# A change to a kernel

A Trainium2 kernel in raw Bass. Each change is traced through the code before it is run; then its result is given, and at the end why.

## The inputs

From the reference program:

~~~python
D_MODEL = 2048
BATCH = 1
SEQ = 256
DEPTH = 2
HEAD_DIM = 128
MIX_WIDTH = 2048
Q_BLOCK = 128
ROPE_THETA = 10000.0
EPS = 1e-6
MASKED = -1e30
FORCED = 1e9
NSA_HEADS = 8
NSA_KV_GROUPS = 2
NSA_CMP_LEN = 32
NSA_CMP_STRIDE = 16
NSA_CMP_HIDDEN = 256
NSA_SEL_LEN = 64
NSA_SEL_TOPN = 16
NSA_WINDOW = 512
DIFF_HEADS = 4
DIFF_QK_DIM = 64
DIFF_V_DIM = 128
DSA_HEADS = 12
DSA_KV_HEADS = 4
IDX_HEADS = 16
IDX_DIM = 64
DSA_TOPK_MAX = 256
MEM_HEADS = 4
MEM_LEN = 256
EVEN_SPLITS = (
    NSA_HEADS * HEAD_DIM,
    6 * NSA_KV_GROUPS * HEAD_DIM,
    NSA_HEADS * 3,
    NSA_HEADS * HEAD_DIM,
    DIFF_HEADS * 2 * DIFF_QK_DIM,
    DIFF_HEADS * 2 * DIFF_QK_DIM,
    DIFF_HEADS * DIFF_V_DIM,
    DIFF_HEADS * DIFF_V_DIM,
    MEM_HEADS * HEAD_DIM,
    MEM_HEADS * HEAD_DIM,
)
EVEN_IN = sum(EVEN_SPLITS)
ODD_IN = sum(ODD_SPLITS)
DEPTH_2 = 1
POOL_WIDTH = 1024
POOL_WINDOWS = (2, 4, 8, 16)
POOL_GROUPS = len(POOL_WINDOWS)
POOL_GROUP = POOL_WIDTH // POOL_GROUPS
def setup_inputs(seed=0):
    out = dict(first_inputs(seed))
    for name, value in second_inputs(seed + 1).items():
        if name != "x":
            out[name + "_2"] = value
    return out
def setup_inputs(seed=0):
    import zlib
    import numpy as np
    out = dict(_drawn_inputs(seed))
    spreads = {}
    factors = {'norm_gain': 3.049,
     'mem_norm_gain': 8.0,
     'mem_qk_gain': 8.0,
     'nsa_qk_gain': 8.0,
     'diff_qk_gain': 5.539,
     'diff_lambda': 7.103,
     'diff_subln_gain': 6.381,
     'dsa_qk_gain': 8.0,
     'g_mix_2': 4.806,
     'g_cross_2': 8.0,
     'g_mem_2': 8.0,
     'g_ffn_2': 64.0,
     'g_final_2': 7.839}
    for name, (base, spread) in spreads.items():
        noise = np.random.default_rng([zlib.crc32(name.encode()), seed]).standard_normal(out[name].shape)
        drawn = base * np.exp(spread * noise) if base else spread * noise
        out[name] = __import__('jax').numpy.asarray(drawn.astype(out[name].dtype))
    for name, factor in factors.items():
        out[name] = (out[name] * factor).astype(out[name].dtype)
    return out
~~~

## The kernel

This version passes the check below. Parts that the changes do not touch are left out, as marked.

~~~python
import math
from contextlib import ExitStack
import concourse.bass as bass
from concourse import mybir
import numpy as np
F32 = mybir.dt.float32
F32R = mybir.dt.float32r
BF16 = mybir.dt.bfloat16
I32 = mybir.dt.int32
U32 = mybir.dt.uint32
ALU = mybir.AluOpType
ACT = mybir.ActivationFunctionType
AX = mybir.AxisListType.X
P = 128
D = 2048
S = 256
NT = S // P
KC = D // P
DH = 128
# ... lines 20 to 22 left out
RAW = 4
COLS = 512
STEP_GZ, STEP_CI = 352, 368
N_CMP, CMP_STRIDE, CMP_LEN, CMP_HID = 15, 16, 32, 256
E1 = 128
# ... lines 28 to 70 left out
        self.src, self.shape = src, shape
# ... lines 72 to 75 left out
def build_in(nc, A, out, ctx):
    def sb(name, shape, dt=F32):
        return ctx.enter_context(nc.sbuf_tensor(name, shape, dt))
    def sem(name):
        return ctx.enter_context(nc.semaphore(name))
    ps = ctx.enter_context(nc.psum_tensor("ps", [P, 8, 512], F32))
# ... lines 82 to 85 left out
    raw = sb("raw", [P, RAW, 2048])
    w_hi = sb("w_hi", [P, 2, 2048], F32R)
    w_lo = sb("w_lo", [P, 2, 2048], F32R)
    c_hi = sb("c_hi", [P, 2, S], F32R)
    c_lo = sb("c_lo", [P, 2, S], F32R)
# ... lines 91 to 98 left out
    def W(off, *shape):
        n = int(np.prod(shape))
        assert off + n <= WORK, (off, shape)
        v = work[:, off:off + n]
        if len(shape) == 2:
            v = v.rearrange("p (a b) -> p a b", a=shape[0])
        elif len(shape) == 3:
            v = v.rearrange("p (a b c) -> p a b c", a=shape[0], b=shape[1])
        return v
    landed = [sem(f"landed{s}") for s in range(RAW)]
    hi_done = sem("hi_done")
    lo_done = sem("lo_done")
    item_used = sem("item_used")
# ... lines 112 to 140 left out
    rel_used = sem("rel_used")
    const_in = sem("const_in")
    mem_in = sem("mem_in")
    mem_half = sem("mem_half")
    late_in = sem("late_in")
    bank_done = sem("bank_done")
# ... lines 147 to 153 stand in the diff
    x_in = sem("x_in")
    fin_in = sem("fin_in")
    fin_sum = sem("fin_sum")
    fin_var = sem("fin_var")
    fin_sd = sem("fin_sd")
    dve_out = sem("dve_out")
# ... lines 160 to 162 left out
    gelu_done = sem("gelu_done")
# ... lines 164 to 173 left out
    hv_ready = sem("hv_ready")
# ... lines 175 to 177 left out
    flushed = sem("flushed")
    gate_ready = sem("gate_ready")
    gate_used = sem("gate_used")
    c_hi_done = sem("c_hi_done")
    c_lo_done = sem("c_lo_done")
# ... lines 183 to 188 left out
        def __init__(self, w, c0, c1, dst, step=COLS, order=(0, 1, 2, 3)):
# ... lines 190 to 280 left out
    QTR = 32
    PARTS = E1 // QTR
    order = [("U", 0), ("U", 1)]
    for q in range(PARTS):
        order.append(("V", q))
        if q + 2 < PARTS:
# ... lines 287 to 294 stand in the diff
            self.first, self.blocks, self.split = len(turn_counts) - 1, blocks, split
            for b, (_, outs) in enumerate(blocks):
                a, d = turn_counts[-1]
                n = len(outs)
                if split:
                    turn_counts.append((a + n, d + n))
                elif (self.first + b) % 2 == 0 and not dve_only:
# ... lines 302 to 311 left out
    def row_turn(src, gain, quarters=(0, 1, 2, 3), shift=0):
# ... lines 313 to 317 left out
        return Turn(blocks, split=True)
    units = []
    class Attention:
        def __init__(self, us, aside=False, spare=False):
# ... lines 322 to 324 left out
            self.rework = us[0]["kind"] in ("diff", "dilated")
            self.depth = 2 if self.rework or not aside else 1
            for n, u in enumerate(us, self.first):
                u["bank"], u["banks"] = (4 + n % 2, 2) if aside or spare else ((4, 5, 2, 3)[n % 4], 4)
# ... lines 329 to 381 left out
    ROPE_C = W(23952, 256)
# ... lines 383 to 424 left out
    plan["ad"] = Attention(plain_units(
        8, lambda h: DQT[:, h], lambda h: DKT[:, h],
        lambda h: (lambda c_: D_PROJ[:, c_, 3072 + h * DH:3072 + (h + 1) * DH]),
        lambda t, h: Y[:, t, h * DH:(h + 2) * DH], mask=mask2, causal_keys=True, kind="dilated"), aside=True)
# ... lines 429 to 440 left out
    TG = 8
    STEPS = S // TG
    CTS = [W(QTR * S * q, QTR, S) for q in range(2)]
    E1T = W(19936, S)
    E2T = W(20192, S)
    GT = W(20448, S)
# ... lines 447 to 458 stand in the diff
    V16 = W(12288, NT, 16, 16)
    I16F = W(12800, NT, 16, 16)
    CAND = W(13312, 8, 256)
    SC16 = W(15360, NT, 8, 16)
    CI16F = W(15616, NT, 8, 16)
# ... lines 464 to 471 left out
    plan["keys"] = Turn([([KEYS[:, t, 0] for t in range(NT)] + [KEYS[:, t, 1] for t in range(NT)],
                          [(W(19936, 2 * S), (0, P), (0, 2 * S), None)]),
                         ([KEYS[:, t, 2] for t in range(NT)], [(GT, (0, P), (0, S), None)])])
    mk_kept = nc.dram_tensor("mk_kept", (P, 4, S), F32, kind="Internal").ap()
    mv_kept = nc.dram_tensor("mv_kept", (P, NT, 512), F32, kind="Internal").ap()
# ... lines 477 to 484 left out
    def _(sp):
        for c, landing in ((0, mem_half), (D // 2, mem_in)):
            for t in range(NT):
                sp.dma_start(Y[:, t, c:c + D // 2], A["mem"][t * P:(t + 1) * P, c:c + D // 2]).then_inc(landing, 16)
        for n in range(n_static):
            it = items[n]
            if n == 0:
                sp.wait_ge(mem_half, 32)
            if n == 2:
                sp.wait_ge(mem_in, 32)
            if n >= RAW:
                sp.wait_ge(lo_done, n - RAW + 1)
            dst = raw[:, n % RAW, 0:it.size]
            sp.dma_start(dst, it.src).then_inc(landed[n % RAW], 16)
            if n == RAW - 1:
                for t in range(NT):
                    sp.dma_start(x[:, t], A["x"][0, t * P:(t + 1) * P]).then_inc(x_in, 16)
        uu = A["w_u_t"]
# ... lines 503 to 517 stand in the diff
                    sp.dma_start(raw[:, s], src[bass.ds(4 * i + (q * QTR + s), 1)].rearrange("a p c -> p (a c)")
                                 ).then_inc(landed[s], 16)
        for t in range(NT):
            sp.wait_ge(dve_out, t + 1)
            sp.dma_start(out[0, t * P:(t + 1) * P, 1024:2048], x[:, t, 1024:2048]).then_inc(out_done, 16)
# ... lines 523 to 533 left out
    class Steps:
        def __init__(self, eng, s):
            self.eng, self.s, self.n, self.phase = eng, s, 0, 0
            self.sq = 0
            self.pairs = 0
            self.hands = 0
        def done(self, ins):
            self.n += 1
            ins.then_inc(self.s, 1)
            self.eng.wait_ge(self.s, self.n)
        def meet(self):
            self.arrive()
            self.wait_all()
        def arrive(self):
            self.phase += 1
            self.eng.drain().then_inc(over, 1)
# ... lines 550 to 560 left out
        def pair_at(self, slot):
            self.pairs += 1
            self.eng.drain().then_inc(both, 1)
            yield from self.until(slot)
            self.eng.wait_ge(both, 2 * self.pairs)
        def pair(self):
            self.pairs += 1
            self.eng.drain().then_inc(both, 1)
            self.eng.wait_ge(both, 2 * self.pairs)
        def hand(self):
            self.eng.drain().then_inc(handed, 1)
# ... lines 572 to 583 left out
    def _(pe):
        st = Steps(pe, None)
# ... lines 586 to 608 left out
        def gemm(g, side=None, turned=None, turning=None):
            n_full = sum(w == g.step for w in g.widths)
            def group(i, q, width, turned=None, turning=None, order=(0, 1, 2, 3)):
                par = (g.first + q) % 2
                for j in range(4):
                    if turned:
                        pe.wait_ge(turn_dve, turn_counts[plan[turned].first + 2 * j + 2][1])
                    pe.wait_ge(lo_done, 4 * i + (4 * g.first + j + 1))
                    n = 4 * g.first + j
                    for k in range(4):
                        c = 4 * order[j] + k
                        for t in range(NT):
                            o = ps[:, 2 * par + t, 0:width]
                            hi, lo = hT_hi[:, c, t * P:(t + 1) * P], hT_lo[:, c, t * P:(t + 1) * P]
                            wh = w_hi[:, j % 2, k * width:(k + 1) * width]
                            wl = w_lo[:, j % 2, k * width:(k + 1) * width]
# ... lines 625 to 627 left out
                    mm.then_inc(item_used, 1)
# ... lines 629 to 639 left out
            pairs = n_full // 2 if n_full >= 4 and side is None and not turned and not turning else 0
# ... lines 641 to 655 left out
        def out_part(g, p, rows=None, ahead=0, turning=None, side=None):
# ... lines 657 to 660 left out
            for m, (j, c, begins, ends) in enumerate(steps):
# ... lines 662 to 670 left out
                for k in range(4):
                    for t in range(NT):
                        o = ps[:, 2 * ((g.first + n_sum) % 2) + t, :]
                        hi, lo = hT_hi[:, 4 * j + k, t * P:(t + 1) * P], hT_lo[:, 4 * j + k, t * P:(t + 1) * P]
                        wh, wl = w_hi[:, n % 2, k * COLS:(k + 1) * COLS], w_lo[:, n % 2, k * COLS:(k + 1) * COLS]
# ... lines 676 to 703 left out
        def scores(n):
# ... lines 705 to 708 left out
            for i in range(2):
                o = ps[:, u["bank"], i * w:(i + 1) * w]
                if u["mask"] is not None:
                    pe.matmul(o, identb[:], u["mask"][:, u["tile"], 0:w], start=(i == 0), stop=False,
                              skip_group_check=True)
                    mm = pe.matmul(o, u["q"][i], u["k"][i][:, 0:w], start=False, stop=True, skip_group_check=True)
                else:
                    mm = pe.matmul(o, u["q"][i], u["k"][i][:, 0:w], start=(i == 0), stop=True,
                                   skip_group_check=True)
# ... lines 718 to 788 left out
        def cmp_gemm(side):
            for j in range(2):
                pe.wait_ge(evac_act, cmp_act0 - 1 + j)
                pe.wait_ge(evac_dve, cmp_dve0 - 1 + j)
                for q in range(4):
# ... lines 794 to 796 left out
                    for l in range(8):
# ... lines 798 to 801 left out
                        first, last = q + l == 0, q == 3 and l == 7
# ... lines 803 to 807 left out
        def first_side():
# ... lines 809 to 813 left out
            yield from turn_steps(plan["raw"])
# ... lines 815 to 826 left out
            for j in range(2):
                for g in range(2):
                    for c in range(2):
                        mm = pe.matmul(ps[0:N_CMP, 7, (2 * j + g) * P:(2 * j + g + 1) * P],
                                       CHT[:, j, c, g * 16:g * 16 + N_CMP], W2[:, j, c], start=(c == 0), stop=(c == 1),
                                       skip_group_check=True)
# ... lines 833 to 959 left out
        out_part(g_out2, 1, rows="y2", ahead=2, turning=("mem2", (3, 5, 6)))
# ... lines 961 to 973 left out
        for j in range(4):
            n = 4 * co_first + j
            pe.wait_ge(lo_done, n + 1)
            for t in range(NT):
# ... lines 978 to 980 left out
                for k in range(4):
                    hi, lo = hT_hi[:, k, t * P:(t + 1) * P], hT_lo[:, k, t * P:(t + 1) * P]
                    wh, wl = w_hi[:, n % 2, k * 512:(k + 1) * 512], w_lo[:, n % 2, k * 512:(k + 1) * 512]
# ... lines 984 to 986 left out
            mm.then_inc(item_used, 1)
# ... lines 988 to 1008 left out
        for g in range(4):
# ... lines 1010 to 1012 left out
            for j in range(4):
                n = 4 * (pq_first + g) + j
                pe.wait_ge(lo_done, n + 1)
                if g == 0:
                    pe.wait_ge(turn_dve, turn_counts[plan["x4"].first + 2 * j + 2][1])
                for k in range(4):
                    for c in range(4):
# ... lines 1020 to 1022 left out
                        last = j == 3 and k == 3
                        kc = 4 * j + k
                        pe.matmul(o, w_hi[:, n % 2, a:a + P], hT_hi[:, kc], start=first, stop=False,
                                  skip_group_check=True)
                        pe.matmul(o, w_hi[:, n % 2, a:a + P], hT_lo[:, kc], start=False, stop=False,
                                  skip_group_check=True)
                        mm = pe.matmul(o, w_lo[:, n % 2, a:a + P], hT_hi[:, kc], start=False, stop=last,
                                       skip_group_check=True)
                mm.then_inc(item_used, 1)
# ... lines 1032 to 1039 left out
        def activations(i, s, q):
            pe.wait_ge(lo_done, 4 * i + (u_first[q] + s + 1))
            if q > 0:
                pe.wait_ge(sums_done, 4 * i + ((q - 1) * QTR + s + 1))
                for k0 in range(0, KC, 2):
                    for k in (k0, k0 + 1):
                        pe.matmul(ps[:, s % 2, :], w_hi[:, s % 2, k * P:(k + 1) * P],
                                  hT[:, k].rearrange("p n t -> p (n t)"), start=(k == 0), stop=False,
                                  skip_group_check=True)
                    for k in (k0, k0 + 1):
                        mm = pe.matmul(ps[:, s % 2, 0:S], w_lo[:, s % 2, k * P:(k + 1) * P], hT_hi[:, k], start=False,
                                       stop=(k == KC - 1), skip_group_check=True)
                mm.then_inc(item_used, 1)
                return
            pe.wait_ge(gelu_done, 4 * i + (s + 1))
            o = ps[:, s % 2, 0:S]
            for k in range(KC):
                wh, wl = w_hi[:, s % 2, k * P:(k + 1) * P], w_lo[:, s % 2, k * P:(k + 1) * P]
                pe.matmul(o, wh, hT_hi[:, k], start=(k == 0), stop=False)
# ... lines 1059 to 1079 stand in the diff
                ch, cl = c_hi[:, s % 2, t * P:(t + 1) * P], c_lo[:, s % 2, t * P:(t + 1) * P]
# ... lines 1081 to 1111 stand in the diff
                activations(i, s, 0)
        st.take()
        turn(plan["keys"])
        pe.drain().then_inc(gate_ready, 2)
# ... lines 1116 to 1132 stand in the diff
                for s in range(RAW):
# ... lines 1134 to 1145 stand in the diff
    ANG_R, ANG_CS = W(18528, NT, 2, 16), W(19648 + 32, NT, 2, 16)
    def sm(a, n=1):
        return small[:, a:a + n]
    def hv(ap, h):
        return ap.rearrange("p (h d) -> p h d", h=h)
    def head_jobs(t, c0, n, dh, g, scale=1.0, rope=True, step=None):
        step = step or n
        return [(t[:, tile, c0 + h * dh:c0 + (h + step) * dh], step, dh, g, scale, rope, tile)
                for h in range(0, n, step) for tile in range(NT)]
# ... lines 1155 to 1160 left out
    J_aq = head_jobs(A_PROJ, 0, 8, DH, 0, SCALE, step=4)
    J_cmp = [(KCN[0:N_CMP], 2, DH, 1, 1.0, True, "cmp")]
    ROPE_A = W(24240, NT, 256)
    J_c = head_jobs(C_PROJ, 0, 12, DH, 0, SCALE, step=6) + head_jobs(C_PROJ, 1536, 4, DH, 1)
# ... lines 1165 to 1169 left out
    def _(act):
        st = Steps(act, act_step)
# ... lines 1172 to 1179 left out
        def split(q, s, size):
            if not isinstance(q, int) or 4 * q + s >= 2:
                act.wait_ge(item_used, 4 * q + (s - 1))
            act.wait_ge(landed[s], 16 * q + 16)
            act.activation(w_hi[:, s % 2, 0:size], raw[:, s, 0:size], ACT.Copy).then_inc(hi_done, 1)
# ... lines 1185 to 1189 left out
        def ahead(n, last=False):
# ... lines 1191 to 1201 left out
        def gemm(g, side=None, turned=None, turning=None, rows=None):
            def evac(i):
                if g.adds:
                    return
                act.wait_ge(item_used, 4 * (g.first + i) + 4)
# ... lines 1207 to 1209 left out
                act.activation(dst, ps[:, 2 * par, 0:w], ACT.Copy, scale=sm(NR)).then_inc(evac_act, 1)
# ... lines 1211 to 1224 left out
        def out_part(g, p, rows=None, fore=0, turning=None, side=None):
# ... lines 1226 to 1249 left out
        def turn_steps(T):
            for b, (srcs, outs) in enumerate(T.blocks):
# ... lines 1252 to 1257 left out
                elif n % 2 == 0:
                    act.wait_ge(turn_ready, n + 1)
                    for dst, (r0, r1), (c0, c1), scale in outs:
# ... lines 1261 to 1263 left out
                        act.activation(dst, src, ACT.Copy, scale=scale or 1.0).then_inc(turn_act, 1)
# ... lines 1265 to 1380 left out
            yield from turn_steps(plan["raw"])
# ... lines 1382 to 1624 left out
        out_part(g_out2, 1, rows="y2", fore=2, turning=("mem2", (3, 5, 6)))
# ... lines 1626 to 1666 left out
        def pq_evac(g):
            act.wait_ge(item_used, 4 * (pq_first + g) + 4)
            act.activation(PQT[:, 4 * g:4 * g + 2], ps[:, 2 * (g % 2), :].rearrange("p (a t) -> p a t", a=2),
                           ACT.Copy).then_inc(evac_act, 1)
        def take_scores(g):
            act.wait_ge(key_ready, 2 * g + 1)
            act.activation(SC[:, 0, 4 * g:4 * g + 4], ps[:, 4 + 2 * g % 4, :].rearrange("p (a t) -> p a t", a=4),
                           ACT.Copy).then_inc(key_act, 1)
# ... lines 1675 to 1687 left out
        act.drain().then_inc(gelu_done, 2)
        st.meet()
        def activate(i, s, q):
            c = CTS[q % 2][:, bass.ds(4 * i + s, 1)].rearrange("p a t -> p (a t)")
            if q > 0:
                act.wait_ge(sums_done, 4 * i + ((q - 1) * QTR + s + 3))
                act.activation(c, c, ACT.Gelu_apprx_tanh).then_inc(gelu_done, 1)
                return
            act.wait_ge(item_used, 4 * i + (u_first[q] + s + 1))
# ... lines 1697 to 1707 stand in the diff
                    act.activation(SC16, SC16, ACT.Exp)
# ... lines 1709 to 1718 stand in the diff
        LOOPS = QTR // RAW
        settle()
# ... lines 1721 to 1774 stand in the diff
        act.activation(sm(144), sm(145), ACT.Sqrt)
        for t in range(NT):
            for b in range(4 * t, 4 * t + 4):
                act.wait_ge(fin_add, b + 1)
                act.activation(W(512 * b, 512), x[:, t, (b % 4) * 512:(b % 4 + 1) * 512], ACT.Square,
# ... lines 1780 to 1782 left out
        for t in range(NT):
            act.wait_ge(fin_r, t + 1)
            act.wait_ge(fin_mul, 2 * t + 2)
            act.activation(x[:, t, 0:1024], XG[:, t], ACT.Copy, scale=sm(136 + t)).then_inc(act_out, 1)
# ... lines 1787 to 1798 left out
    def _(dve):
        st = Steps(dve, dve_step)
        done = st.done
# ... lines 1802 to 1804 left out
        def split(q, s, size):
            dve.wait_ge(hi_done, 4 * q + (s + 1))
            dve.tensor_tensor(w_lo[:, s % 2, 0:size], raw[:, s, 0:size], w_hi[:, s % 2, 0:size].bitcast(F32),
                              ALU.subtract).then_inc(lo_done, 1)
# ... lines 1809 to 1813 left out
        def ahead(n, last=False):
# ... lines 1815 to 1825 left out
        def gemm(g, side=None, turned=None, turning=None, normed=False):
            def evac(i):
                dve.wait_ge(item_used, 4 * (g.first + i) + 4)
                par, w = (g.first + i) % 2, g.widths[i]
                if g.adds:
                    for t in range(NT):
                        xs = x[:, t, i * g.step:i * g.step + w]
# ... lines 1833 to 1851 left out
        def out_part(g, p, rows=None, fore=0, turning=None, side=None):
            first, sum0, steps = g.part(p)
            n_sum = sum0
            def evac(m):
                dve.wait_ge(item_used, first + m + 1)
                for t in range(NT):
                    xs = x[:, t, steps[m][1] * COLS:(steps[m][1] + 1) * COLS]
# ... lines 1859 to 1874 left out
        def norm_part(slot, short):
            if slot == (1 if short else 3):
                norms[0] += 1
                dve.wait_ge(norm_sum, 2 * norms[0])
                dve.tensor_scalar(sm(NSUM, 2), sm(NSUM, 2), 1.0 / D, EPS, ALU.mult, ALU.add).then_inc(norm_var, 1)
# ... lines 1880 to 1886 left out
        def turn_steps(T):
            for b, (srcs, outs) in enumerate(T.blocks):
                n = T.first + b
                if T.split:
                    for m, (hi, lo, (c0, c1), gain) in enumerate(outs):
                        dve.wait_ge(turn_act, turn_counts[n + 1][0])
                        src = ps[:, 4 + n % 4, c0:c1]
                        if gain is None:
                            dve.tensor_tensor(lo, src, hi.bitcast(F32), ALU.subtract).then_inc(turn_dve, 1)
# ... lines 1896 to 1921 left out
                    dve.tensor_reduce(sm(NEG + 2 * (n % 4), 2), hv(ps[:, units[n]["bank"], 0:2 * w], 2), AX, ALU.max,
                                      negate=True).then_inc(m_ready, 1)
# ... lines 1924 to 1970 left out
        def rotate_steps(src, dst, n, dh, C, Sn, r=None, rows=P, ta=TA, tb=TB_):
# ... lines 1972 to 2104 left out
            yield from turn_steps(plan["raw"])
# ... lines 2106 to 2394 left out
        out_part(g_out2, 1, rows="y2", fore=2, turning=("mem2", (3, 5, 6)))
# ... lines 2396 to 2408 left out
        for j in range(4):
            ahead(4 * co_first + j, j == 3)
            dve.wait_ge(item_used, 4 * co_first + j + 1)
            for t in range(NT):
                xs = x[:, t, j * 512:(j + 1) * 512]
# ... lines 2414 to 2418 left out
        dve.tensor_scalar(sm(NSUM, 2), sm(NSUM, 2), 1.0 / D, EPS, ALU.mult, ALU.add).then_inc(norm_var, 1)
# ... lines 2420 to 2431 left out
        def pq_evac(g):
            dve.wait_ge(item_used, 4 * (pq_first + g) + 4)
# ... lines 2434 to 2495 left out
        for g in range(4):
            for j in range(4):
# ... lines 2498 to 2506 left out
                elif g > 1 or j > 2 and g > 0:
# ... lines 2508 to 2512 left out
        LOOPS = QTR // RAW
        def u_split(i, s, q):
            split(i + (u_first[q] // 4 + (s + 2) // 4), (s + 2) % 4, 2048)
        settle()
        spent = 0.0
        for n in range(QTR - 2):
            u_split(n // 4, n % 4, 0)
# ... lines 2520 to 2524 left out
        u_split(LOOPS - 1, RAW - 2, 0)
        st.pair()
        for t in range(NT):
            done(dve.tensor_reduce(MXK[:, t], SC16[:, t], AX, ALU.add))
            done(dve.reciprocal(MXK[:, t], MXK[:, t]))
            done(dve.tensor_tensor(hv(KEYS[:, t, 2], 8), SC16[:, t], MXK[:, t].unsqueeze(2).broadcast_to([P, 8, 16]),
                                   ALU.mult))
        st.hand()
        dve.drain().then_inc(sums_done, 1)
        turn(plan["keys"])
# ... lines 2535 to 2659 stand in the diff
            done(dve.tensor_reduce(sm(136 + t), sm(128 + 4 * t, 4), AX, ALU.add))
            dve.tensor_scalar(sm(136 + t), sm(136 + t), 1.0 / D, EPS, ALU.mult, ALU.add).then_inc(fin_var, 1)
        def inverse(t):
            dve.wait_ge(fin_sd, t + 1)
            dve.reciprocal(sm(136 + t), sm(138 + t)).then_inc(fin_r, 1)
# ... lines 2665 to 2686 left out
    rows = [a.pop("mem_norm_gain")[None], a.pop("norm_gain")] + [
        a.pop(k) for k in ("g_mix_2", "g_mem_2", "g_cross_2", "g_ffn_2")]
# ... lines 2689 to 2695 left out
    def cut(w, step=COLS):
        rows, width = w.shape
# ... lines 2698 to 2707 left out
    for c0, c1, step in ((EM, EVEN_IN, COLS), (EB, EM, COLS), (EA_KV, EA_G, COLS), (0, EA_KV, COLS), (EA_G, EB, STEP_GZ)):
        a[f"even_w.{c0}"] = cut(w[:, c0:c1], step)
    w = a.pop("odd_w_in")[0]
    for c0, c1, step in ((OM, ODD_IN, COLS), (OI, OZ, STEP_CI), (0, OI, COLS), (OZ, OM, COLS)):
# ... lines 2712 to 2729 left out
~~~

## The check

Each version is built for the chip and then run in the instruction-level simulator with its race detector on. The run must end, and the outputs must be finite and agree with the reference within bounds. A version can fail by a data race, a semaphore race, a deadlock, NaN or inf, wrong values, a read of memory that it has not written, or a refusal by the build. The simulator fills memory that was never written with NaN and refuses most reads of bytes that still belong to an earlier tile.

## Change 1, to the kernel above

~~~diff
--- before.py
+++ after.py
@@ -147,7 +147,10 @@
     quarter_sq = sem("quarter_sq")
     rows_act = sem("rows_act")
     rows_dve = sem("rows_dve")
-    c_used = sem("c_used")
+    kept = sem("kept")
+    gates_out = sem("gates_out")
+    gates_in = sem("gates_in")
+    weighed = sem("weighed")
     fin_add = sem("fin_add")
     fin_mul = sem("fin_mul")
     fin_r = sem("fin_r")
@@ -287,8 +290,8 @@
             order.append(("U", q + 2))
     u_first = [n_static + QTR * order.index(("U", q)) for q in range(PARTS)]
     v_first = [n_static + QTR * order.index(("V", q)) for q in range(PARTS)]
-    HALVED, HLOOPS = PARTS - 2, QTR // RAW // 2
-    c_first = [QTR * (q + (q > HALVED)) for q in range(PARTS)]
+    LASTU = PARTS - 2
+    c_first = [QTR * q for q in range(PARTS)]
     turn_counts = [(0, 0)]
     class Turn:
         def __init__(self, blocks, split=False, dve_only=False):
@@ -447,12 +450,18 @@
     IOTA = W(20704, P)
     def WB(off, *shape):
         return W(off, int(np.prod(shape)) // 2).bitcast(BF16)
-    hot_r = WB(16384, 2, TG, P).rearrange("p (b t r) -> p b t r", b=2, t=TG)
-    hot_e = WB(17408, 2, TG, QTR).rearrange("p (b t e) -> p b t e", b=2, t=TG)
-    hot_g = WB(17664, 2, 3, TG, QTR).rearrange("p (b n t e) -> p b n t e", b=2, n=3, t=TG)
-    GATES = WB(18432, 3, S).rearrange("p (n t) -> p n t", n=3)
-    E1B, E2B, IOTA_B = WB(18816, S), WB(18944, S), WB(19072, P)
-    REST = W(19136, 2, S)
+    TP = TG // 2
+    hot_r = WB(16384, 2, TP, P, 2).rearrange("p (b u r j) -> p b u r j", b=2, u=TP, j=2)
+    hot_e = WB(17408, 2, TP, E1, 2).rearrange("p (b u e j) -> p b u e j", b=2, u=TP, j=2)
+    hot_g = WB(18432, 2, TP, 3, E1, 2).rearrange("p (b u n e j) -> p b u n e j", b=2, u=TP, n=3, j=2)
+    GATES = WB(21504, S // 2, 3, 2).rearrange("p (u n j) -> p u n j", n=3, j=2)
+    E1B, E2B = [WB(21888 + 128 * k, S // 2, 2).rearrange("p (u j) -> p u j", j=2) for k in range(2)]
+    IOTA_B = WB(22144, P, 2).rearrange("p (r j) -> p r j", j=2)
+    REST = W(22272, 2, S)
+    KEPT = PARTS - 1
+    STAGE = W(22784, 2, KEPT * QTR * TG)
+    GBUF = W(16384, STEPS, QTR, TG)
+    gates_kept = nc.dram_tensor("gates_kept", (P, KEPT, STEPS, QTR * TG), F32, kind="Internal").ap()
     PQT = W(0, KC, S)
     SKT = W(4096, 2, P)
     SC = W(8192, NT, 16, P)
@@ -503,15 +512,6 @@
         vv = A["w_v_2"][0].rearrange("(r c) d -> c r d", c=E1)
         for n, (what, q) in enumerate(order):
             base, src = n_static + QTR * n, uu if what == "U" else vv
-            if (what, q) == ("V", HALVED):
-                for k in range(2):
-                    with sp.Fori(0, HLOOPS) as i:
-                        for s in range(RAW):
-                            sp.wait_ge(lo_done, 4 * i + (base + 16 * k + s - RAW + 1))
-                            rows = src[bass.ds(8 * i + (q * QTR + 2 * s), 2)][:, :, 1024 * (1 - k):1024 * (2 - k)]
-                            sp.dma_start(raw[:, s].rearrange("p (a c) -> p a c", a=2), rows.rearrange("a p c -> p a c")
-                                         ).then_inc(landed[s], 16)
-                continue
             with sp.Fori(0, QTR // RAW) as i:
                 for s in range(RAW):
                     sp.wait_ge(lo_done, 4 * i + (base + s - RAW + 1))
@@ -1059,21 +1059,23 @@
                 pe.matmul(o, wh, hT_lo[:, k], start=False, stop=False)
                 mm = pe.matmul(o, wl, hT_hi[:, k], start=False, stop=(k == KC - 1))
             mm.then_inc(item_used, 1)
-        def dense(i, s, g, bank=2):
-            n = g * STEPS + s + 1
+        def dense(i, s):
+            n = s + 1
             b = s % 2
             pe.wait_ge(rows_ready, 4 * i + n)
             pe.wait_ge(hot_ready, 4 * i + n)
-            pe.wait_ge(gate_used, 4 * i + n)
+            pe.wait_ge(kept, 4 * i + n)
             for k in range(TG):
-                o = ps[:, bank + b, k * QTR:(k + 1) * QTR]
+                o = ps[:, 2 + 2 * b + k // 4, (k % 4) * E1:(k % 4 + 1) * E1]
                 for n in range(3):
-                    mm = pe.matmul(o, hot_r[:, b, k], hot_g[:, b, n, k], start=n == 0, stop=n == 2)
+                    mm = pe.matmul(o, hot_r[:, b, k // 2, :, k % 2], hot_g[:, b, k // 2, n, :, k % 2],
+                                   start=n == 0, stop=n == 2)
             mm.then_inc(gate_ready, 1)
         def outputs(i, s, q, first, last):
             pe.wait_ge(lo_done, 4 * i + (v_first[q] + s + 1))
             pe.wait_ge(c_lo_done, 4 * i + (c_first[q] + s + 1))
-            fresh = range(8) if q == 0 else range(4) if q <= HALVED else (2, 3)
+            fresh = range(8) if q == 0 else range(2) if q <= LASTU else ()
+            ends = range(2) if q < LASTU else range(8) if q > LASTU else ()
             for b in range(8):
                 t, n = b // 4, b % 4
                 o = ps[:, b, :]
@@ -1081,31 +1083,10 @@
                 wh, wl = w_hi[:, s % 2, n * 512:(n + 1) * 512], w_lo[:, s % 2, n * 512:(n + 1) * 512]
                 pe.matmul(o, ch, wh, start=first and b in fresh, stop=False, skip_group_check=True)
                 pe.matmul(o, ch, wl, start=False, stop=False, skip_group_check=True)
-                mm = pe.matmul(o, cl, wh, start=False,
-                               stop=last and (q == PARTS - 1 or b < 4), skip_group_check=True)
-                if last and b < 7:
+                mm = pe.matmul(o, cl, wh, start=False, stop=last and b in ends, skip_group_check=True)
+                if last and b < 7 and b in ends:
                     mm.then_inc(bank_done, 1)
             mm.then_inc(item_used, 1)
-        def half_outputs(i, s, k, first=False):
-            pe.wait_ge(lo_done, 4 * i + (v_first[HALVED] + 16 * k + s + 1))
-            for j in range(2):
-                if j == 1:
-                    if first and k == 1:
-                        pe.wait_ge(flushed, 4 * HALVED + 2)
-                    dense(i + 4 * k, s, PARTS - 1, 2 * k)
-                pe.wait_ge(c_lo_done, 8 * i + (c_first[HALVED] + 32 * k + 2 * s + j + 1))
-                for t in (1, 0):
-                    if first and k == 1 and j + t == 0:
-                        pe.wait_ge(gate_used, STEPS * (PARTS - 1) + 16 + 2)
-                    for m in range(2):
-                        o = ps[:, 4 * t + 2 * (1 - k) + m, :]
-                        ch, cl = c_hi[:, j, t * P:(t + 1) * P], c_lo[:, j, t * P:(t + 1) * P]
-                        a = 1024 * j + 512 * m
-                        wh, wl = w_hi[:, s % 2, a:a + 512], w_lo[:, s % 2, a:a + 512]
-                        pe.matmul(o, ch, wh, start=first and j == 0 and t == 0, stop=False, skip_group_check=True)
-                        pe.matmul(o, ch, wl, start=False, stop=False, skip_group_check=True)
-                        mm = pe.matmul(o, cl, wh, start=False, stop=False, skip_group_check=True)
-                mm.then_inc(item_used if j else c_used, 1)
         LOOPS = QTR // RAW
         with pe.Fori(0, LOOPS) as i:
             for s in range(RAW):
@@ -1116,17 +1097,9 @@
         with pe.Fori(0, LOOPS) as i:
             for s in range(RAW):
                 activations(i, s, 1)
-                dense(i, s, 0)
+                dense(i, s)
         st.meet()
         for q in range(PARTS):
-            if q == HALVED:
-                for k in range(2):
-                    for s in range(RAW):
-                        half_outputs(0, s, k, s == 0)
-                    with pe.Fori(1, HLOOPS) as i:
-                        for s in range(RAW):
-                            half_outputs(i, s, k)
-                continue
             for s in range(RAW):
                 outputs(0, s, q, s == 0, False)
             with pe.Fori(1, LOOPS - 1) as i:
@@ -1134,12 +1107,11 @@
                     outputs(i, s, q, False, False)
             for s in range(RAW):
                 outputs(LOOPS - 1, s, q, False, s == RAW - 1)
-            if q < HALVED:
-                pe.wait_ge(flushed, 4 * q + 2)
+            if q < LASTU:
+                pe.wait_ge(flushed, 2 * q + 2)
                 with pe.Fori(0, LOOPS) as i:
                     for s in range(RAW):
                         activations(i, s, q + 2)
-                        dense(i, s, q + 1)
                 st.meet()
     NSUM, NSD, NR = 186, 188, 190
     SS, RR, NEG, RSUM, RINV, LAMC, M8 = 0, 64, 132, 140, 148, 156, 168
@@ -1697,11 +1669,25 @@
             act.activation(c, ps[:, s % 2, 0:S], ACT.Gelu_apprx_tanh).then_inc(gelu_done, 1)
         def u_split(i, s, q):
             split(i + (u_first[q] // 4 + (s + 2) // 4), (s + 2) % 4, 2048)
+        def keep(i, s):
+            act.wait_ge(gate_used, 4 * i + (s + 3))
+            act.wait_ge(gates_out, 64 * i + 16 * (s + 1))
+            act.activation(STAGE[:, s % 2].rearrange("p (e t) -> p e t", t=TG),
+                           ps[:, 2 + 2 * (s % 2):4 + 2 * (s % 2), :].rearrange("p a (t e) -> p e (a t)", t=TG // 2)[:, QTR:E1],
+                           ACT.Copy).then_inc(kept, 1)
+            act.wait_ge(kept, 4 * i + (s + 3))
+            act.dma_start(gates_kept[:, :, bass.ds(4 * i + s, 1)].rearrange("p q a x -> p (q a) x"),
+                          STAGE[:, s % 2].rearrange("p (q x) -> p q x", q=KEPT)).then_inc(gates_out, 16)
+        def fetch(q):
+            act.dma_start(GBUF.rearrange("p a e t -> p (a e t)"), gates_kept[:, q - 1].rearrange("p a x -> p (a x)")
+                          ).then_inc(gates_in, 16)
         def u_part(q):
             with act.Fori(0, LOOPS - 1) as i:
                 for s in range(RAW):
                     u_split(i, s, q)
                     activate(i, s, q)
+                    if q == 1:
+                        keep(i, s)
             for s in range(RAW):
                 if q == 0 and s == RAW - 2:
                     st.pair()
@@ -1709,10 +1695,12 @@
                 if s < RAW - 1 or q == 0:
                     u_split(LOOPS - 1, s, q)
                 activate(LOOPS - 1, s, q)
+                if q == 1:
+                    keep(LOOPS - 1, s)
                 if q == 0 and s == RAW - 2:
                     st.pair()
         def high(i, s, q):
-            if not isinstance(i, int) or 4 * i + s >= 2 or q > HALVED and s == 1:
+            if not isinstance(i, int) or 4 * i + s >= 2 or q > LASTU:
                 act.wait_ge(item_used, 4 * i + (v_first[q] + s - 1))
             act.activation(c_hi[:, s % 2], CTS[q % 2][:, bass.ds(4 * i + s, 1)].rearrange("p a t -> p (a t)"),
                            ACT.Copy).then_inc(c_hi_done, 1)
@@ -1721,54 +1709,45 @@
         u_part(0)
         turn(plan["keys"])
         st.pair()
+        act.drain().then_inc(kept, 2)
+        act.drain().then_inc(gates_out, 32)
         u_part(1)
         st.meet()
-        def half_high(i, s, k, j):
-            if j == 0:
-                act.wait_ge(c_used, 4 * i + (16 * k + s))
-            elif not isinstance(i, int) or 16 * k + 4 * i + s > 0:
-                act.wait_ge(item_used, 4 * i + (v_first[HALVED] + 16 * k + s))
-            act.activation(c_hi[:, j], CTS[HALVED % 2][:, bass.ds(8 * i + (2 * s + j), 1)].rearrange("p a t -> p (a t)"),
-                           ACT.Copy).then_inc(c_hi_done, 1)
-        def half_step(i, s, k, end=False):
-            half_high(i, s, k, 1)
-            split(i + (v_first[HALVED] // 4 + 4 * k + (s + 1) // 4), (s + 1) % 4, 2048)
-            if not (end and s == 3):
-                half_high(i + (s + 1) // 4, (s + 1) % 4, k, 0)
-            elif k == 0:
-                half_high(0, 0, 1, 0)
+        act.wait_ge(gates_out, 32 + 16 * STEPS)
+        fetch(1)
         for q in range(PARTS):
             def v_step(i, s, last):
                 if not (last and s == 3):
                     high(i + (s + 1) // 4, (s + 1) % 4, q)
-                if not (last and (s >= 2 and q == PARTS - 1 or s == 3)):
+                elif q == LASTU:
+                    high(0, 0, q + 1)
+                if not (last and (s >= 2 and q == PARTS - 1 or s == 3 and q != LASTU)):
                     split(i + (v_first[q] // 4 + (s + 2) // 4), (s + 2) % 4, 2048)
-            if q == HALVED:
-                half_high(0, 0, 0, 0)
-                for k in range(2):
-                    with act.Fori(0, HLOOPS - 1) as i:
-                        for s in range(RAW):
-                            half_step(i, s, k)
-                    for s in range(RAW):
-                        half_step(HLOOPS - 1, s, k, True)
-                continue
-            if q > HALVED:
-                act.wait_ge(gate_used, STEPS * PARTS + 2)
-                act.wait_ge(c_used, QTR)
-            high(0, 0, q)
-            if q > HALVED:
-                split(v_first[q] // 4, 1, 2048)
+            if q <= LASTU:
+                high(0, 0, q)
+                u_split(LOOPS - 1, RAW - 1, q + 1)
+            else:
                 act.dma_start(GFIN, A["g_final_2"].partition_broadcast(P)).then_inc(fin_in, 16)
-            if q < HALVED:
-                u_split(LOOPS - 1, RAW - 1, q + 1)
             for s in range(RAW):
                 v_step(0, s, False)
-            with act.Fori(1, LOOPS - 1) as i:
+            if q == 1:
+                act.wait_ge(weighed, 16 + QTR)
+                fetch(3)
+            if q == 0:
+                with act.Fori(1, 6) as i:
+                    for s in range(RAW):
+                        v_step(i, s, False)
+                act.wait_ge(weighed, 16)
+                fetch(2)
                 for s in range(RAW):
-                    v_step(i, s, False)
+                    v_step(LOOPS - 2, s, False)
+            else:
+                with act.Fori(1, LOOPS - 1) as i:
+                    for s in range(RAW):
+                        v_step(i, s, False)
             for s in range(RAW):
                 v_step(LOOPS - 1, s, True)
-            if q < HALVED:
+            if q < LASTU:
                 split(LOOPS - 1 + v_first[q] // 4 + 1, 1, 2048)
                 u_part(q + 2)
                 st.meet()
@@ -2535,125 +2514,125 @@
         dve.drain().then_inc(gate_used, 2)
         u_split(LOOPS - 1, RAW - 1, 0)
         st.pair()
-        def hots(i, s, g):
-            dve.wait_ge(gate_ready, 4 * i + (g * STEPS + s + 1))
-            tokens = bass.ds(4 * TG * i + TG * s, TG)
-            dve.tensor_tensor(hot_e[:, s % 2], IOTA_B[:, g * QTR:(g + 1) * QTR].unsqueeze(1).broadcast_to([P, TG, QTR]),
-                              E2B[:, tokens].unsqueeze(2).broadcast_to([P, TG, QTR]), ALU.is_equal
+        def hots(i, s):
+            dve.wait_ge(gate_ready, 4 * i + (s + 1))
+            pairs = bass.ds(4 * TP * i + TP * s, TP)
+            dve.tensor_tensor(hot_e[:, s % 2], IOTA_B.unsqueeze(1).broadcast_to([P, TP, E1, 2]),
+                              E2B[:, pairs].unsqueeze(2).broadcast_to([P, TP, E1, 2]), ALU.is_equal
                               ).then_inc(hv_ready, 1)
-            dve.tensor_tensor(hot_r[:, s % 2], IOTA_B.unsqueeze(1).broadcast_to([P, TG, P]),
-                              E1B[:, tokens].unsqueeze(2).broadcast_to([P, TG, P]), ALU.is_equal
+            dve.tensor_tensor(hot_r[:, s % 2], IOTA_B.unsqueeze(1).broadcast_to([P, TP, P, 2]),
+                              E1B[:, pairs].unsqueeze(2).broadcast_to([P, TP, P, 2]), ALU.is_equal
                               ).then_inc(rows_ready, 1)
-            dve.wait_ge(hv_ready, 4 * i + (g * STEPS + s + 1))
-            dve.tensor_tensor(hot_g[:, s % 2], hot_e[:, s % 2].unsqueeze(1).broadcast_to([P, 3, TG, QTR]),
-                              GATES[:, :, tokens].unsqueeze(3).broadcast_to([P, 3, TG, QTR]), ALU.mult
+            dve.wait_ge(hv_ready, 4 * i + (s + 1))
+            dve.tensor_tensor(hot_g[:, s % 2], hot_e[:, s % 2].unsqueeze(2).broadcast_to([P, TP, 3, E1, 2]),
+                              GATES[:, pairs].unsqueeze(3).broadcast_to([P, TP, 3, E1, 2]), ALU.mult
                               ).then_inc(hot_ready, 1)
-        def weigh(i, s, g, bank=2):
-            dve.wait_ge(gate_ready, 4 * i + (g * STEPS + s + 3))
-            c = CTS[g % 2][:, :, bass.ds(4 * TG * i + TG * s, TG)]
-            dve.tensor_tensor(c, c, ps[:, bank + s % 2, 0:TG * QTR].rearrange("p (t e) -> p e t", t=TG), ALU.mult
-                              ).then_inc(gate_used, 1)
+        def weigh(i, s):
+            dve.wait_ge(gate_ready, 4 * i + (s + 3))
+            c = CTS[0][:, :, bass.ds(4 * TG * i + TG * s, TG)]
+            dve.tensor_tensor(c, c, ps[:, 2 + 2 * (s % 2):4 + 2 * (s % 2), :].rearrange(
+                "p a (t e) -> p e (a t)", t=TG // 2)[:, 0:QTR], ALU.mult).then_inc(gate_used, 1)
+        def weigh_pair(i, s):
+            c = CTS[1][:, bass.ds(8 * i + 2 * s, 2)].rearrange("p a (n t) -> p a n t", t=TG)
+            dve.tensor_tensor(c, c, GBUF[:, :, bass.ds(8 * i + 2 * s, 2)].rearrange("p n a t -> p a n t"), ALU.mult
+                              ).then_inc(weighed, 1)
+        def weigh_item(i, s, q):
+            dve.wait_ge(gelu_done, 4 * i + (2 + QTR * q + s + 1))
+            c = CTS[q % 2][:, bass.ds(4 * i + s, 1)].rearrange("p a (n t) -> p (a n) t", t=TG)
+            dve.tensor_tensor(c, c, GBUF[:, :, bass.ds(4 * i + s, 1)].rearrange("p n a t -> p (n a) t"), ALU.mult
+                              ).then_inc(weighed, 1)
         def add_halves(i, s, q):
             dve.wait_ge(item_used, 4 * i + (u_first[q] + s + 1))
             dve.tensor_reduce(CTS[q % 2][:, bass.ds(4 * i + s, 1)].rearrange("p a t -> p (a t)"),
                               ps[:, s % 2, :].rearrange("p (n t) -> p t n", n=2), AX, ALU.add).then_inc(sums_done, 1)
-        def weave(q, g):
+        def weave():
             def step(i, s, last=False):
-                more = not (last and s == RAW - 1)
-                if more:
-                    hots(i + (s + 1) // RAW, (s + 1) % RAW, g)
-                    u_split(i, s, q)
-                elif g == HALVED:
-                    hots(0, 0, g + 1)
-                add_halves(i, s, q)
-                weigh(i, s, g)
-            hots(0, 0, g)
+                if not (last and s == RAW - 1):
+                    hots(i + (s + 1) // RAW, (s + 1) % RAW)
+                    u_split(i, s, 1)
+                add_halves(i, s, 1)
+                weigh(i, s)
+            hots(0, 0)
             with dve.Fori(0, LOOPS - 1) as i:
                 for s in range(RAW):
                     step(i, s)
             for s in range(RAW):
                 step(LOOPS - 1, s, True)
+        def u_part(q):
+            def step(i, s, last=False):
+                if not (last and s == RAW - 1):
+                    u_split(i, s, q)
+                add_halves(i, s, q)
+                if s > 0:
+                    weigh_item(i, s - 1, q)
+                elif not isinstance(i, int) or i > 0:
+                    weigh_item(i - 1, RAW - 1, q)
+            dve.wait_ge(gates_in, 16 * q)
+            for s in range(RAW):
+                step(0, s)
+            with dve.Fori(1, LOOPS - 1) as i:
+                for s in range(RAW):
+                    step(i, s)
+            for s in range(RAW):
+                step(LOOPS - 1, s, True)
+            weigh_item(LOOPS - 1, RAW - 1, q)
         dve.drain().then_inc(sums_done, 1)
-        dve.tensor_copy(IOTA_B, IOTA)
-        dve.tensor_copy(E1B, E1T)
-        dve.tensor_copy(E2B, E2T)
-        done(dve.tensor_copy(GATES[:, 0], GT))
-        done(dve.tensor_tensor(REST[:, 0], GT, GATES[:, 0], ALU.subtract))
-        done(dve.tensor_copy(GATES[:, 1], REST[:, 0]))
-        done(dve.tensor_tensor(REST[:, 1], REST[:, 0], GATES[:, 1], ALU.subtract))
-        done(dve.tensor_copy(GATES[:, 2], REST[:, 1]))
-        weave(1, 0)
-        st.meet()
-        def half_low(i, s, k, j):
-            dve.wait_ge(c_hi_done, 8 * i + (c_first[HALVED] + 32 * k + 2 * s + j + 1))
-            dve.tensor_tensor(c_lo[:, j], CTS[HALVED % 2][:, bass.ds(8 * i + (2 * s + j), 1)].rearrange("p a t -> p (a t)"),
-                              c_hi[:, j].bitcast(F32), ALU.subtract).then_inc(c_lo_done, 1)
-        def half_step(i, s, k, end=False):
-            g = PARTS - 1
-            closing = end and s == 3
-            half_low(i, s, k, 1)
-            if k == 1 and isinstance(i, int) and i + s == 0:
-                for b in (2, 3):
-                    xs = x[:, 0, b * 512:(b + 1) * 512]
-                    dve.wait_ge(item_used, v_first[HALVED] + 16)
-                    dve.tensor_tensor(xs, xs, ps[:, b, :], ALU.add).then_inc(flushed, 1)
-            if not (closing and k == 1):
-                hots(i + 4 * k + (s + 1) // 4, (s + 1) % 4, g)
-            else:
-                weigh(i + 4 * k, s, g, 2 * k)
-            split(i + (v_first[HALVED] // 4 + 4 * k + (s + 1) // 4), (s + 1) % 4, 2048)
-            if not closing:
-                half_low(i + (s + 1) // 4, (s + 1) % 4, k, 0)
-            elif k == 0:
-                half_low(0, 0, 1, 0)
-            if not (closing and k == 1):
-                weigh(i + 4 * k, s, g, 2 * k)
+        dve.tensor_copy(IOTA_B, IOTA.unsqueeze(2).broadcast_to([P, P, 2]))
+        dve.tensor_copy(E1B, E1T.rearrange("p (u j) -> p u j", j=2))
+        dve.tensor_copy(E2B, E2T.rearrange("p (u j) -> p u j", j=2))
+        GT2, REST2 = GT.rearrange("p (u j) -> p u j", j=2), REST.rearrange("p k (u j) -> p k u j", j=2)
+        done(dve.tensor_copy(GATES[:, :, 0], GT2))
+        done(dve.tensor_tensor(REST2[:, 0], GT2, GATES[:, :, 0], ALU.subtract))
+        done(dve.tensor_copy(GATES[:, :, 1], REST2[:, 0]))
+        done(dve.tensor_tensor(REST2[:, 1], REST2[:, 0], GATES[:, :, 1], ALU.subtract))
+        done(dve.tensor_copy(GATES[:, :, 2], REST2[:, 1]))
+        weave()
+        st.meet()
         for q in range(PARTS):
-            def low_c(i, s):
+            def low_c(i, s, q=q):
                 dve.wait_ge(c_hi_done, 4 * i + (c_first[q] + s + 1))
                 dve.tensor_tensor(c_lo[:, s % 2], CTS[q % 2][:, bass.ds(4 * i + s, 1)].rearrange("p a t -> p (a t)"),
                                   c_hi[:, s % 2].bitcast(F32), ALU.subtract).then_inc(c_lo_done, 1)
             def v_step(i, s, last):
                 if not (last and s == 3):
                     low_c(i + (s + 1) // 4, (s + 1) % 4)
-                if not (last and (s >= 2 and q == PARTS - 1 or s == 3)):
+                elif q == LASTU:
+                    low_c(0, 0, q + 1)
+                if not (last and (s >= 2 and q == PARTS - 1 or s == 3 and q != LASTU)):
                     split(i + (v_first[q] // 4 + (s + 2) // 4), (s + 2) % 4, 2048)
-            if q == HALVED:
-                half_low(0, 0, 0, 0)
-                for k in range(2):
-                    if k:
-                        for s in range(RAW):
-                            half_step(0, s, 1)
-                    with dve.Fori(k, HLOOPS - 1) as i:
-                        for s in range(RAW):
-                            half_step(i, s, k)
-                    for s in range(RAW):
-                        half_step(HLOOPS - 1, s, k, True)
-                continue
-            low_c(0, 0)
-            if q < HALVED:
+            if q <= LASTU:
+                low_c(0, 0)
                 u_split(LOOPS - 1, RAW - 1, q + 1)
-            else:
-                split(v_first[q] // 4, 1, 2048)
             for s in range(RAW):
                 v_step(0, s, False)
-            with dve.Fori(1, LOOPS - 1) as i:
+            if q == 0:
                 for s in range(RAW):
-                    v_step(i, s, False)
+                    v_step(1, s, False)
+                dve.wait_ge(gates_in, 16)
+                with dve.Fori(0, 4) as i:
+                    for s in range(RAW):
+                        v_step(i + 2, s, False)
+                        weigh_pair(i, s)
+                for s in range(RAW):
+                    v_step(LOOPS - 2, s, False)
+            else:
+                with dve.Fori(1, LOOPS - 1) as i:
+                    for s in range(RAW):
+                        v_step(i, s, False)
             for s in range(RAW):
                 v_step(LOOPS - 1, s, True)
             def bank_ends(b):
                 if b < 7:
-                    dve.wait_ge(bank_done, 7 * (q - (q > HALVED)) + b + 1)
+                    dve.wait_ge(bank_done, 2 * min(q, LASTU) + b + 1)
                 else:
                     dve.wait_ge(item_used, v_first[q] + QTR)
                 xs = x[:, b // 4, (b % 4) * 512:(b % 4 + 1) * 512]
                 return dve.tensor_tensor(xs, xs, ps[:, b, :], ALU.add)
-            if q < HALVED:
-                for b in range(4):
+            if q < LASTU:
+                for b in range(2):
                     bank_ends(b).then_inc(flushed, 1)
                 split(LOOPS - 1 + v_first[q] // 4 + 1, 1, 2048)
-                weave(q + 2, q + 1)
+                u_part(q + 2)
                 st.meet()
         def variance(t):
             dve.wait_ge(fin_sum, 4 * t + 4)
~~~

### Trace

1. Hunks in order.
 - Semaphores: `c_used` goes; `kept`, `gates_out`, `gates_in`, `weighed` come.
 - `LASTU = 2` and `c_first = [0, 32, 64, 96]` replace the halved quarter.
 - Layout: `hot_r` 16384–17408, `hot_e` to 18432, `hot_g` to 21504, `GATES` to 21888, `E1B`/`E2B` to 22144, `IOTA_B` to 22272, `REST` to 22784, `STAGE` to 24320; `GBUF` is 16384–24576 over all of them; `gates_kept` is in DRAM.
 - sp: the special load for V2 goes.
 - PE: `dense` uses banks 2–5 for all 128 columns; `outputs` has new `fresh`/`ends`; `half_outputs` goes.
 - ACT: `keep` (PSUM to `STAGE` to DRAM), `fetch` (DRAM to `GBUF`), a new V2/V3 chain.
 - DVE: pair-packed `hots`, `weigh` for quarter 0, `weigh_pair` for 1, `weigh_item` for 2 and 3, a new flush of two banks.

2. Space. `GBUF` ends at 24576, and the unchanged `ROPE_A = W(24240, NT, 256)` already reaches 24752 under the same assert, so it fits.

3. Does `hot_g` destroy `E1T`, `E2T`, `GT` and `IOTA` (19936–20832) too early? Their copies into `IOTA_B`, `E1B`, `E2B` and `GATES` precede `weave()` on DVE. The last `done(...)` waits on a later DVE instruction, and the Trainium skill gives this queue as strict FIFO. The source writes end before `st.pair()`. Closed.

4. Shapes of `hots`. Step m takes pairs 4m to 4m+3 (`4 * TP * i + TP * s`), tokens 8m to 8m+7. PE reads `hot_r[:, b, k // 2, :, k % 2]`, which is token 8m+k. `hot_g` is written as `[P, 4, 3, 128, 2]`, four free dimensions. The output is one contiguous run. Input 0 folds to 4 × 3 × 256. `GATES` has strides 6, 2, 0, 1 and folds to 12 × 128 × 2. Every operand thus fits three free dimensions after folding. Whether the builder folds each one separately does not show in the printed lines, so no refusal is claimed.

5. PSUM handshake.
 - `dense(m)` waits `kept >= m+1`. The drain gives 2 and `keep(m-2)` brings m+1.
 - `keep(m)` waits `gate_used >= m+3`, which `weigh(m)` reaches from its initial 2.
 - So in one bank pair PE writes, then DVE reads, then ACT reads, one after another. Activations use banks 0 and 1.
 - `hots(m)` waits `gate_ready >= m+1`, which `dense(m-2)` gives from 2. For m = 0, 1, 2 and 31 the counts agree.
 - Token order: `(a t)` in `weigh` is bank × 4 + t = k, as `dense` writes it. Closed.

6. Cycle in the weave? ACT's `keep(m)` needs `weigh(m)`, which needs `dense(m)`, which needs `hots(m)` and `keep(m-2)`. `hots(m+1)` needs only `dense(m-1)`. Everything points backwards, so there is no deadlock.

7. `STAGE` reuse. `keep(m)` writes `STAGE[:, m % 2]`, then `act.dma_start(gates_kept..., STAGE[:, s % 2]...).then_inc(gates_out, 16)`. The guard is `act.wait_ge(gates_out, 64 * i + 16 * (s + 1))`, so 16(m+1), with 32 given by the drain.
 - m = 0: needs 16, has 32. DMA 0 is issued.
 - m = 1: needs 32, has 32. DMA 1 is issued; nothing waits for DMA 0.
 - m = 2: needs 48, that is 16 increments after the drain. It intends DMA 0 finished so that slot 0 may be overwritten.
 
 Can increments other than DMA 0's meet that wait? Up to 32 can come, 16 from each DMA, and both add to the same semaphore.

8. Is there any order between DMA 0 and DMA 1? `act.wait_ge(kept, 4 * i + (s + 3))` before the issue is the copy's own completion only. Between the two keeps stand `u_split` and `activate`, whose waits are on `landed`, `item_used` and `sums_done`; none depends on `gates_out`. Both go on ACT's hardware queue. The Trainium skill's DMA page says completion there is not FIFO per issuing engine: each of up to 16 engines posts its own +1, and two DMAs in flight on one semaphore can fill each other's count. It asks for one semaphore per slot in flight. With, say, 10 increments from DMA 0 and 6 from DMA 1 the wait at m = 2 passes while DMA 0 still reads `STAGE[:, 0]`.
 - Middle trip, m = 16: needs 272. DMAs 0–13 are meant done (32 + 224 = 256), and DMAs 14 and 15 can share the remaining 16.
 - Last, m = 31: needs 512; DMAs 29 and 30 can share likewise.
 
 The kernel's own loads use `landed[s]` per raw slot, which avoids this. The suspicion stands: different increments can meet the wait, and the overwrite of `STAGE` is unordered behind it.

9. The later wait `gates_out >= 32 + 16 * STEPS` = 544 is the full total and is met only by all 32 DMAs, so `fetch(1)` reads finished DRAM. `st.meet()` before it retires the hot buffers below `GBUF`.

10. `gates_in`: fetches are serial. `fetch(2)` follows `weighed >= 16`, after DVE's 16 `weigh_pair` calls, each behind `gates_in >= 16`. `fetch(3)` follows `weighed >= 48`, reached in `u_part(2)`. One DMA is in flight at a time, so the counts 16, 32, 48 are exact. ACT's wait after V0 step 5 cannot block DVE: the last `low_c(6, 0)` there needs `high(6, 0)`, which ACT issued before waiting.

11. `weigh_item(m)` in U2/U3 waits `gelu_done >= 2 + 32q + m + 1`, exactly that item's gelu. `add_halves(m)` precedes `weigh_item(m-1)`, so no cycle. The merges `(n a)` and `(q a)` have a = 1.

12. Output banks. V0 starts all eight, then flushes 0 and 1 (`bank_done` 1, 2; `flushed` 2). V1 restarts 0 and 1 (`bank_done` 3, 4; `flushed` 4). V2 restarts them after U3, and V3 starts none. V3's waits run 5 to 11, matching seven increments. Banks 2–7 accumulate throughout, untouched by U2 and U3.

13. V2 to V3: `high(0, 0, 3)` waits `item_used >= v_first[3] - 1`, which frees `c_hi[0]` (item 30). The following `split` of slot 1 waits `v_first[3]`, so the `GFIN` load comes after all V2 items. Closed.

14. Weighing. Values, banks and waits agree elsewhere. The fault met first is `gates_out` at m = 2 in the weave: two DMAs in flight count on one semaphore and the wait asks for the older one only. Its consequence would be a torn `STAGE`, but the ambiguous wait comes before that. The remaining doubts are whether the detector orders DMAs of one queue, and the folding in step 4. The forecast is a semaphore race.

Verdict before the run: it fails with a semaphore race (chance of passing: 27 in 100).

### Result

The version failed with a semaphore race.

~~~text
SemaphoreRace: Activation (I-13812) waits for semaphore $146 gates_out >= 48, which can be met by Activation (I-13752) (incremented it to 48) and also by Activation (I-13780) (incremented it to 64): on hardware the wait may pass after either.
~~~

## Trying a fix

Steps 7 and 8 found it. The message's `gates_out >= 48` is the wait of `keep` at m = 2. I-13752, reaching 48, is likely DMA 0; I-13780, reaching 64, likely DMA 1. A repair must give each `STAGE` slot its own semaphore and count.

~~~diff
--- before.py
+++ after.py
@@ -149,5 +149,5 @@
     rows_dve = sem("rows_dve")
     kept = sem("kept")
-    gates_out = sem("gates_out")
+    gates_out = [sem(f"gates_out{b}") for b in range(2)]
     gates_in = sem("gates_in")
     weighed = sem("weighed")
@@ -1672,5 +1672,5 @@
         def keep(i, s):
             act.wait_ge(gate_used, 4 * i + (s + 3))
-            act.wait_ge(gates_out, 64 * i + 16 * (s + 1))
+            act.wait_ge(gates_out[s % 2], 32 * i + 16 * (s // 2))
             act.activation(STAGE[:, s % 2].rearrange("p (e t) -> p e t", t=TG),
                            ps[:, 2 + 2 * (s % 2):4 + 2 * (s % 2), :].rearrange("p a (t e) -> p e (a t)", t=TG // 2)[:, QTR:E1],
@@ -1678,5 +1678,5 @@
             act.wait_ge(kept, 4 * i + (s + 3))
             act.dma_start(gates_kept[:, :, bass.ds(4 * i + s, 1)].rearrange("p q a x -> p (q a) x"),
-                          STAGE[:, s % 2].rearrange("p (q x) -> p q x", q=KEPT)).then_inc(gates_out, 16)
+                          STAGE[:, s % 2].rearrange("p (q x) -> p q x", q=KEPT)).then_inc(gates_out[s % 2], 16)
         def fetch(q):
             act.dma_start(GBUF.rearrange("p a e t -> p (a e t)"), gates_kept[:, q - 1].rearrange("p a x -> p (a x)")
@@ -1711,8 +1711,8 @@
         st.pair()
         act.drain().then_inc(kept, 2)
-        act.drain().then_inc(gates_out, 32)
         u_part(1)
         st.meet()
-        act.wait_ge(gates_out, 32 + 16 * STEPS)
+        for b in range(2):
+            act.wait_ge(gates_out[b], 8 * STEPS)
         fetch(1)
         for q in range(PARTS):
~~~

Step m now waits for 16 * (m // 2) on its slot's semaphore, exactly the DMAs issued earlier from that slot, and its own DMA follows the wait. At m = 2 only DMA 0 counts; at m = 31 the wait is 240. Both end at 256, which `fetch(1)` awaits. The drain's credit becomes needless, and one more semaphore is taken. A fault later in the V parts may still be hidden, but the printed counts there agree. Chance of passing: 80 in 100.

The patched version passed the check.

The run confirms that one `gates_out` semaphore per `STAGE` slot cures the fault, with DMAs of the two slots still free to overlap and nothing of the change given up. "A repair must give each `STAGE` slot its own semaphore" is too strong: one semaphore and a wait for every DMA issued so far would also do, without that overlap. Dropping the drain's credit was not tested alone, and the patched version was not run on a chip.

## Why change 1 failed

The deciding rule is in the Trainium skill's DMA page: completion is not FIFO per issuing engine, each DMA engine posts its own increment, and two DMAs in flight on one semaphore can fill each other's count. Before the change there was no `STAGE` and no DMA out of it: `weigh` multiplied each `dense` result into `CTS` straight from PSUM. By that page a chip could overwrite `STAGE` while the older DMA still reads it, storing wrong gates; not run.

The trace in hindsight. Step 8 decided it, on the count of step 7, and both hold. The result settles step 14's doubt whether the detector orders two DMAs of one queue: it does not order their completion increments. The patched version keeps the `hot_g` multiply unchanged, so step 4's doubt about folding is settled for the build as well. Step 13's closing of the `GFIN` load rests on a left-out line, since the place of `GFIN` is not printed; the patched version keeps that load and passed.

To carry over. When a change double-buffers a staging tile that DMAs drain, check whether a slot's reuse wait counts on a semaphore that the other slot's in-flight DMA also increments; give each slot its own, or wait for every DMA issued so far.
